# A change to a kernel

A Trainium2 kernel in raw Bass. Each change is traced through the code before it is run; then its result is given, and at the end why.

## The inputs

From the reference program:

~~~python
D_MODEL = 1024
BATCH = 1
SEQ = 1024
DEPTH = 2
N_META = 16
GRID_W = 64
N_MIXERS = 3
RMS_EPS = 1e-6
NA_HEADS = 16
NA_HEAD_DIM = D_MODEL // NA_HEADS
WIN_H = 8
WIN_W = 16
COL_QBLOCK = WIN_W
COL_KBLOCK = 2 * WIN_W
GQA_Q_HEADS = 16
GQA_KV_HEADS = 4
GQA_HEAD_DIM = D_MODEL // GQA_Q_HEADS
Q_BLOCK = 128
ROPE_THETA = 10000.0
ML_HEADS = 4
ML_QK_DIM = D_MODEL // (2 * ML_HEADS)
ML_V_DIM = D_MODEL // ML_HEADS
ML_CHUNK = 64
FFN_RAW = -(-8 * D_MODEL // 3)
FFN_HIDDEN = -(-FFN_RAW // 256) * 256
kernel_name = 'hybrid_natten_gqa_mlstm_encoder'
_drawn_inputs = setup_inputs
def setup_inputs(seed: int = 0) -> dict:
    key = jax.random.key(seed)
    ks = jax.random.split(key, 24)
    f32 = jnp.float32
    n_a = len(range(0, DEPTH, N_MIXERS))
    n_b = len(range(1, DEPTH, N_MIXERS))
    n_c = len(range(2, DEPTH, N_MIXERS))
    def w(k, shape, fan_in):
        return jax.random.normal(k, shape, f32) * (fan_in ** -0.5)
    def gain(k, shape):
        return 1.0 + 0.05 * jax.random.normal(k, shape, f32)
    gqa_cols = (GQA_Q_HEADS + 2 * GQA_KV_HEADS) * GQA_HEAD_DIM
    ml_cols = 2 * ML_HEADS * ML_QK_DIM + 2 * ML_HEADS * ML_V_DIM + 4 * ML_HEADS
    ib = 0.1 * jax.random.normal(ks[15], (n_c, 2, ML_HEADS), f32)
    fb = jnp.linspace(3.0, 6.0, ML_HEADS, dtype=f32) + 0.1 * jax.random.normal(ks[16], (n_c, 2, ML_HEADS), f32)
    c_gate_bias = jnp.stack([ib[:, 0], fb[:, 0], ib[:, 1], fb[:, 1]], axis=1)
    return {
        'x': jax.random.normal(ks[0], (BATCH, SEQ, D_MODEL), f32),
        'meta_tokens': jax.random.normal(ks[1], (N_META, D_MODEL), f32),
        'norm_mix': gain(ks[2], (DEPTH, D_MODEL)),
        'norm_ffn': gain(ks[3], (DEPTH, D_MODEL)),
        'norm_final': gain(ks[4], (D_MODEL,)),
        'a_w_qkv': w(ks[5], (n_a, D_MODEL, 3 * D_MODEL), D_MODEL),
        'a_rel_bias': 0.5 * jax.random.normal(ks[6], (n_a, NA_HEADS, 2 * WIN_H - 1, 2 * WIN_W - 1), f32),
        'a_meta_bias': 0.1 * jax.random.normal(ks[7], (n_a, NA_HEADS, N_META), f32),
        'a_w_o': w(ks[8], (n_a, D_MODEL, D_MODEL), D_MODEL),
        'b_w_qkv': w(ks[9], (n_b, D_MODEL, gqa_cols), D_MODEL),
        'b_q_norm': gain(ks[10], (n_b, GQA_HEAD_DIM)),
        'b_k_norm': gain(ks[11], (n_b, GQA_HEAD_DIM)),
        'b_w_o': w(ks[12], (n_b, D_MODEL, D_MODEL), D_MODEL),
        'c_w_in': w(ks[13], (n_c, D_MODEL, ml_cols), D_MODEL),
        'c_gate_bias': c_gate_bias,
        'c_out_norm': gain(ks[14], (n_c, ML_HEADS * ML_V_DIM)),
        'c_w_o': w(ks[17], (n_c, ML_HEADS * ML_V_DIM, D_MODEL), ML_HEADS * ML_V_DIM),
        'ffn_w1': w(ks[18], (DEPTH, D_MODEL, FFN_HIDDEN), D_MODEL),
        'ffn_w3': w(ks[19], (DEPTH, D_MODEL, FFN_HIDDEN), D_MODEL),
        'ffn_w2': w(ks[20], (DEPTH, FFN_HIDDEN, D_MODEL), FFN_HIDDEN),
    }
def setup_inputs(seed=0):
    import zlib
    import numpy as np
    out = dict(_drawn_inputs(seed))
    spreads = {}
    factors = {'norm_mix': 3.271, 'a_meta_bias': 8.0, 'b_q_norm': 8.0, 'b_k_norm': 8.0}
    for name, (base, spread) in spreads.items():
        noise = np.random.default_rng([zlib.crc32(name.encode()), seed]).standard_normal(out[name].shape)
        drawn = base * np.exp(spread * noise) if base else spread * noise
        out[name] = __import__('jax').numpy.asarray(drawn.astype(out[name].dtype))
    for name, factor in factors.items():
        out[name] = (out[name] * factor).astype(out[name].dtype)
    return out
~~~

## The kernel

This version passes the check below. Parts that the changes do not touch are left out, as marked.

~~~python
from contextlib import ExitStack
import numpy as np
import concourse.bass as bass
from concourse import mybir
from concourse.alu_op_type import AluOpType as ALU
F32 = mybir.dt.float32
F32R = mybir.dt.float32r
BF16 = mybir.dt.bfloat16
ACT = mybir.ActivationFunctionType
AX = mybir.AxisListType
P = 128
D = 1024
# ... lines 13 to 52 left out
KT = 9
# ... lines 54 to 74 left out
OPS = [20, 18]
RING = [4, 3]
SUMS = 8
ITS = FIT - 2
QUADS = 2 * (ITS + 1)
LOADS = [21, 20, 30, 12, 20, 21]
RAWS = 6
A22, A11, A21, A12, S3 = range(5)
ROLES = [[(0, 1, 2, 3, 4), (1, 4, 2, 5, 3)], [(0, 1, 2, 3, 4), (5, 0, 2, 4, 1)]]
DOWN = [(5, 2, 4, 0), (3, 5, 2, 1)]
TAIL = (0, 4, 3, 5)
QBANK = [[(7, 4, 6, 3), (1, 2, 5, 7)], [(0, 1, 2, 7), (5, 3, 6, 4)]]
EBANK = [(5, 2), (0, 6)]
def banks(ap, l=0):
    return ap.rearrange("p (b c) -> p b c", b=BANKS[l][0])
def width(l, c):
    return min(BANKS[l][1], USED[l] - BANKS[l][1] * c)
def build(nc, A, C, out):
    es = ExitStack()
    with es:
        def sem(name):
            return es.enter_context(nc.semaphore(name))
        def sb(name, shape, dt, stack=None):
            return (stack or es).enter_context(nc.sbuf_tensor(name, shape, dt))
        oh_spill = nc.dram_tensor("oh_spill", (P, KC, TP), F32, kind="Internal").ap()
        ol_spill = nc.dram_tensor("ol_spill", (P, KC, TP), F32, kind="Internal").ap()
        h_spill = nc.dram_tensor("h_spill", (P, KC, TP), F32, kind="Internal").ap()
        bias_shifts = nc.dram_tensor("bias_shifts", (CB * (NH * ARR * EW + 1),), F32, kind="Internal").ap()
        shifted = bias_shifts.rearrange("(c n) -> c n", n=NH * ARR * EW + 1)
        bias_rows = bias_shifts[0:CB * NH * ARR * EW].rearrange("(c h a e) -> c h a e", h=NH, a=ARR, e=EW)
        PS = es.enter_context(nc.psum_tensor("PS", [P, 8, 512], F32))
        D0, D1 = 0, 3
        STAT_AT = [D1, D1, 5, D1]
        OB = (5, 3)
        wraw = sb("wraw", [P, 2, 512], F32)
        wh = sb("wh", [P, 2, 512], F32R)
        wl = sb("wl", [P, 2, 512], F32R)
        rstd = sb("rstd", [P, TP], F32)
        ssq = sb("ssq", [P, TP], F32)
        ident = sb("ident", [P, P], F32)
        ones = sb("ones", [P, P], F32)
        gains = sb("gains", [P, 5, KC], F32)
        gnb = sb("gnb", [P, 2], F32)
        ssx = sb("ssx", [P, 9], F32)
        ssv = sb("ssv", [P, 9], F32)
        ssy = sb("ssy", [P, 9], F32)
        sst = sb("sst", [P, 9], F32)
        with ExitStack() as st:
            sb("odd_operands", [P, QW + 2 * TW], F32R, st)
            vg = [sb("vg0", [P, KT, HD], F32, st), sb("vg1", [P, KT, HD], F32, st)]
            rcp = sb("rcp", [P, QB], F32, st)
            sb("uh_rest", [P, KC * TP - QW - 2 * TW - 2 * KT * HD - QB], F32, st)
            sb("odd_queries", [P, QW], F32R, st)
            accp = sb("accp", [P, 2, QB], F32, st)
            accd = sb("accd", [P, 2, QB], F32, st)
            ob2 = sb("ob2", [P, 2, GRID], F32, st)
            ident_r = sb("ident_r", [P, P], F32R, st)
            nmx = sb("nmx", [P, BT], F32R, st)
        with ExitStack() as st:
            c12 = sb("ffn0_block12", [P, 4, CW], F32, st)
            sb("uh_middle", [P, 6 * TP - 4 * CW], F32, st)
            c22_ = sb("ffn0_block22", [P, 4, CW], F32, st)
            sb("uh_end", [P, 2 * TP - 4 * CW], F32, st)
            c11 = sb("ffn0_block11", [P, 4, CW], F32, st)
            sb("ul_middle", [P, 6 * TP - 4 * CW], F32, st)
            c21 = sb("ffn0_block21", [P, 4, CW], F32, st)
        uh = sb("uh", [P, KC, TP], F32R)
        ul = sb("ul", [P, KC, TP], F32R)
        with ExitStack() as st_h:
            h = sb("h", [P, KC, TP], F32, st_h)
            with ExitStack() as st:
                xt = sb("xt", [P, 9, D], F32, st)
                sq_in = sb("sq_in", [P, 2, TP], F32, st)
                graw = sb("graw", [5 * KC, P], F32, st)
            with ExitStack() as st:
                with ExitStack() as st2:
                    sqf1 = sb("sqf1", [P, 2, GRID], F32, st2)
                at1 = sb("at1", [P, 2, GRID], F32, st)
                with ExitStack() as st2:
                    fin = sb("fin", [P, OUTS, D], F32, st2)
                with ExitStack() as st2:
# ... lines 156 to 166 stand in the diff
                    gll = sb("gll", [P, 2, GRID], F32R, st2)
                tsh = sb("tsh", [P, 3, 4, 512], F32R, st)
                tsl = sb("tsl", [P, 3, 4, 512], F32R, st)
            with ExitStack() as st:
                yh = sb("yh", [P, KC, TP], F32R, st)
                yl = sb("yl", [P, KC, TP], F32R, st)
                at0 = sb("at0", [P, 2, TP], F32, st)
                with ExitStack() as st2:
                    u30 = sb("u30", [P, CW], F32, st2)
                    c220 = sb("c220", [P, CW], F32, st2)
                    upraw2 = sb("upraw2", [P, 512], F32, st2)
                sqf0 = sb("sqf0", [P, 2, TP], F32, st)
                upraw0 = sb("upraw0", [P, RAWS - 3, 512], F32, st)
            def rows_of(t, n):
                return t[:, :, :].rearrange("p k t -> p (k t)")[:, 0:KC * n].rearrange("p (k t) -> p k t", k=KC)
            u_hi, u_lo = ([t, y, rows_of(t, T), rows_of(t, GRID)] for t, y in ((uh, yh), (ul, yl)))
            g2h = [[uh[:, 0:2, :], yh[:, 0:2, :]], [ghs, ghl]]
# ... lines 184 to 190 stand in the diff
            wlr = [[wl[:, 0, :], wl[:, 1, :], more(ul, 0), more(ul, 1)], [wl[:, 0, :], wl[:, 1, :], wl2[:, :]]]
            s1s = [ssq[:, 0:CW], ssq[:, 0:512]]
            u2s = [ssq[:, CW:2 * CW], ssq[:, 512:1024]]
            u3s, c22s = [u30[:, :], u3[:, :]], [c220[:, :], c22[:, :]]
            b12, b11, b22, b21 = (bsum[:, i, :, :] for i in range(4))
            blocks = [(c11[:, :, :], c12[:, :, :], c21[:, :, :], c22_[:, :, :]), (b11, b12, b21, b22)]
            def block_of_u(t, j, n, w):
                return t[:, 4 * j:4 * j + 4, w * n:w * n + w]
            def sum_part(l, t, i):
                if l:
                    return t[:, i, :, :]
                return t[:, 2:6, :].rearrange("p k t -> p (k t)")[:, 4 * CW * i:4 * CW * i + 4 * CW].rearrange(
                    "p (k c) -> p k c", c=CW)
            t_hi, t_lo, operands, rest = [], [], [], []
            for l, (xh, xl, th, tl) in enumerate(((yh, yl, uh, ul), (u_hi[3], u_lo[3], tsh, tsl))):
                w = BANKS[l][1]
                t1, t2, t4 = ((sum_part(l, th, i), sum_part(l, tl, i)) for i in range(3))
                t3 = (block_of_u(xh, 0, 1, w), block_of_u(xl, 0, 1, w))
                t_hi.append([t[0] for t in (t1, t2, t3, t4)])
                t_lo.append([t[1] for t in (t1, t2, t3, t4)])
                def of(j, n):
                    return block_of_u(xh, j, n, w), block_of_u(xl, j, n, w)
                operands.append([t4, of(0, 0), t2, t1, t3, of(1, 0), of(1, 1)])
                rest.append([of(0, 2), of(1, 2)] if l == 0 else None)
        with ExitStack() as st:
            pt = sb("pt", [P, 2, 2, 4, 2 * P], F32, st)
            vx = sb("vx", [P, TILES, P], F32, st)
            pm = sb("pm", [P, 2, P], F32, st)
            ohb = sb("ohb", [P, TP], F32R, st)
            sb("h_end", [P, 648], F32, st)
            keys = sb("keys", [P, 2, KN], F32, st)
            q2 = sb("q2", [P, 2, TW], F32, st)
            vals = sb("vals", [P, TP], F32, st)
            sb("vals_end", [P, 4], F32, st)
            pb = sb("pb", [P, 4, 512], F32, st)
            bm = sb("bm", [P, 4, SN], F32, st)
            small = sb("small", [P, 4, 4], F32, st)
            olb = sb("olb", [P, TP], F32R, st)
            mbn = sb("mbn", [P, NH, 2, WC], F32, st)
            maskb = sb("maskb", [P, 2, NJ, WR * WC], BF16, st)
            mb_raw = sb("mb_raw", [P, NH * META], F32, st)
            vt = sb("vt", [P, TILES, P], F32, st)
            biasb = sb("biasb", [P, 2, 2, 2, WR * EW], F32, st)
            bias_table = biasb[0:NH, 0, :, :, :].rearrange("h x y n -> h (x y n)")[:, 0:ARR * EW]
        with ExitStack() as st:
            with ExitStack() as st2:
                sqb = sb("sqb", [P, 2, TP], F32, st2)
                arot = sb("arot", [P, 2, TP], F32, st2)
                cosb = sb("cosb", [P, TP], F32, st2)
                sinb = sb("sinb", [P, TP], F32, st2)
            with ExitStack() as st2:
                pf = sb("pf", [P, PB, 2, QB], F32, st2)
            sb("projection_scratch", [P, 6 * TP + 24], F32, st)
            ks0 = sb("ks0", [P, TW], F32R, st)
            kx0 = sb("kx0", [P, TW], F32R, st)
            with ExitStack() as st2:
                oh = sb("oh", [P, KC, GRID], F32R, st2)
            qc = sb("qc", [P, 2 * NG, GRID], F32, st)
            with ExitStack() as st2:
                ol = sb("ol", [P, KC, GRID], F32R, st2)
            qh0 = sb("qh0", [P, QW], F32R, st)
            qx0 = sb("qx0", [P, QW], F32R, st)
            with ExitStack() as st2:
                sqw = sb("sqw", [P, 2, GRID], F32, st2)
            kvc = sb("kvc", [P, NG, TP], F32, st)
            y_gq = sb("y_gq", [P, QB], F32, st)
            epsx = sb("epsx", [P, QB], F32, st)
            selb = sb("selb", [P, 3, 32], F32, st)
            bcb = sb("bcb", [P, 3, P], F32, st)
            at, sq_ffn, sq_wo = [at0, at1], [sqf0, sqf1], [sqf0, sqw]
            v_gq, r_gq = ssq[:, 0:QB], ssq[:, QB:2 * QB]
            uhf = uh[:, :, :].rearrange("p k t -> p (k t)")
            ulf = ul[:, :, :].rearrange("p k t -> p (k t)")
            qh = [qh0[:, :], uhf[:, 0:QW]]
            qx = [qx0[:, :], ulf[:, 0:QW]]
            ks = [ks0[:, :], uhf[:, QW:QW + TW]]
            kx = [kx0[:, :], uhf[:, QW + TW:QW + 2 * TW]]
        def square_of(k, m, buf):
            if k == 2:
                return (sqf0[:, 0, :], sqf0[:, 1, :], at0[:, 0, :], at0[:, 1, :])[m % 4]
# ... lines 271 to 287 left out
        s_wrd = sem("weight_ready")
# ... lines 289 to 331 left out
        U_NA, U_WO, U_FF, U_GQ = 0, [48, 300], [64, 316], 276
        G_NA, G_GQ = 1, 45
        G_WO, G_FF = [25, G_GQ], [34, G_GQ + 9]
        G_ST = [0, 33, G_GQ - 1, G_FF[1] - 1, G_FF[1] + 10]
        U_S = [U_FF[0] + 8, U_FF[1] + 8]
        U_L = [U_S[0] + OPS[0] * ITS, U_S[1] + OPS[1] * ITS]
# ... lines 338 to 388 left out
        s_sp = sem("head_rstd_spread")
        s_mt = sem("chunk_scaled")
        s_kvm = sem("k_grid_part_scaled")
        s_gsr = sem("qk_root_taken")
        s_grc = sem("qk_rstd_ready")
        s_vgh = sem("gqa_v_by_key")
        s_gqh = sem("gqa_hi_made")
        s_gql = sem("gqa_lo_made")
        s_mx = sem("max_scores_done")
        s_mr = sem("max_taken")
        s_mrow = sem("max_row_spread")
        s_mset = sem("max_row_set")
        s_sc = sem("gqa_scores_done")
        s_gex = sem("gqa_exp_done")
        s_gpv = sem("gqa_pv_done")
        s_gob = sem("gqa_o_made")
        s_gc2 = sem("qk_gains_loaded")
        s_rope = sem("rope_tables_loaded")
        s_gs1 = sem("gqa_hi_parts")
        s_gnb = sem("q_gain_scaled")
        s_sr = sem("silu_scaled")
        s_grcp = sem("gqa_sums_inverted")
        s_pacc = sem("gqa_p_added_by_pool")
        s_dacc = sem("gqa_p_added_by_dve")
        s_sum = sem("gqa_sums_done")
        s_hgt = sem("u_of_ffn1_made")
        s_tt = sem("u_block_sum_made")
        s_tbh = sem("u_block_sum_hi_made")
        s_tl = sem("u_block_sum_ready")
        s_xr = [sem(f"up_raw{i}_loaded") for i in range(RAWS)]
        s_wsum = sem("weight_block_sum_made")
        s_xhi = sem("product_weight_hi_made")
        s_snap = sem("first_product_copied")
        s_u2 = sem("two_products_added")
        s_u3 = sem("three_products_added")
        s_c22 = sem("block22_made")
        s_c21 = sem("block21_made")
        s_c12 = sem("block12_made")
        s_c11 = sem("block11_read")
        s_b22 = sem("gated_block22_made")
        s_ar = sem("gate_row_scaled")
        s_gm = sem("gated_row_made")
        s_dn = sem("down_unit_multiplied")
        s_ha = sem("down_unit_added")
        s_e0 = sem("third_chunk_row0_read")
        s_e1 = sem("third_chunk_row1_read")
        block = es.enter_context(nc.Block())
        @block.sync
        def _(sp):
            def fetch(n, slot, src):
                if not (isinstance(n, int) and n < 2):
                    sp.wait_ge(s_wrd, n - 1)
                if len(src.shape) == 4:
                    dst = wraw[:, slot, :].rearrange("p (k s c) -> p k s c", s=2, c=HD)
                    sp.dma_start(dst[:, :, 0, :], src[:, :, 0, :]).then_inc(s_rawk[slot], 16)
                    sp.dma_start(dst[:, :, 1, :], src[:, :, 1, :]).then_inc(s_raw[slot], 16)
                    return
                dst = wraw[:, slot, 0:src.shape[1] * P].rearrange("p (k c) -> p k c", c=P)
                sp.dma_start(dst, src).then_inc(s_raw[slot], 16)
            def fetch_chunk(n, w, c0):
                for j in range(2):
                    fetch(n + j, j, w[:, 4 * j:4 * j + 4, bass.ds(c0, P)])
            def fetch_products(l):
                w, ops, us, ul_ = [w_1[l], w_3[l]], OPS[l], U_S[l], U_L[l]
                def block_of(r, need, q, i, e, b, j):
                    sp.wait_ge(s_wrd, need)
                    sp.dma_start(rb[l][r].rearrange("p (k c) -> p k c", c=P),
                                 w[q][:, 4 * j:4 * j + 4, bass.ds(2 * P * i + (2 * P * e + P * b), P)]).then_inc(s_xr[r], 16)
                def down(r, need, i, e, d):
                    sp.wait_ge(s_wrd, need)
                    sp.dma_start(rb[l][r].rearrange("p (k c) -> p k c", c=2 * P),
                                 w_2[l][:, bass.ds(2 * i + 2 * e, 2), 2 * P * d:2 * P * d + 2 * P]).then_inc(s_xr[r], 16)
                def first(n, i, e, sums_done=None):
                    r = ROLES[0][0]
                    if sums_done is not None:
                        sp.wait_ge(s_wrd, n - 1)
                    block_of(r[A22], n + (op(l, 0, 11) - ops), 0, i, e, 1, 1)
                    if sums_done is not None:
                        sp.wait_ge(s_wrd, n)
                    block_of(r[A11], n + (op(l, 0, 14) - ops), 0, i, e, 0, 0)
# ... lines 469 to 474 stand in the diff
                    down(d[3], n + op(l, 0, 3), i, 0, 3)
                    down(d[1], n + op(l, 0, 4), i, 0, 1)
                    down(d[2], n + op(l, 0, 5), i, 0, 2)
                    block_of(r[A22], n + op(l, 0, 7), 1, i, 1, 1, 1)
                    block_of(r[A12], n + op(l, 0, 8), 1, i, 1, 0, 1)
                    block_of(r[A21], n + op(l, 0, 9), 1, i, 1, 1, 0)
                    block_of(r[A11], n + op(l, 0, 10), 1, i, 1, 0, 0)
# ... lines 482 to 488 stand in the diff
                    first(ops * i + (us + ops), i, 2)
                    down(DOWN[0][0], ops * i + (us + ops), i, 1, 0)
                others(ul_ - ops, ITS - 1)
                first(ul_, ITS, 1)
                r, d = ROLES[1][1], DOWN[1]
                block_of(r[A22], ul_, 1, ITS, 1, 1, 1)
                block_of(r[A11], ul_ + op(l, 1, 3), 1, ITS, 1, 0, 0)
                block_of(r[A21], ul_ + op(l, 1, 4), 1, ITS, 1, 1, 0)
                block_of(r[A12], ul_ + op(l, 1, 5), 1, ITS, 1, 0, 1)
                for j, o in enumerate((7, 10, 11, 12)):
                    down(d[j], ul_ + op(l, 1, o), ITS, 0, j)
                for j, o in enumerate((14, 14, 15, 16)):
                    down(TAIL[j], ul_ + op(l, 1, o), ITS, 1, j)
            def fetch_wo(l, m0=0):
                with sp.Fori(m0, KC) as m:
                    fetch_chunk(2 * m + U_WO[l], w_o[l], P * m)
            def load_bias(p):
                if p < 2:
                    sp.wait_ge(s_brow, 32)
                else:
                    sp.wait_ge(s_bm, 34 * (p - 1))
                for x in range(2):
                    for r in range(HR):
                        a0 = (7 if x else 11) - r
                        sp.dma_start(biasb[CB * r:CB * r + CB, p % 2, :, x, :],
                                     bias_rows[:, 2 * p:2 * p + 2, a0:a0 + WR, :]
                                     .rearrange("c h a e -> c h (a e)")).then_inc(s_bload[p % 2], 16)
            sp.dma_start(ident[:, :], C["ident"]).then_inc(s_id, 16)
            for f in range(2):
                cols = slice(512 * f, 512 * f + 512)
                for i in range(8):
                    sp.dma_start(xt[:, i, cols], x_g[:, HR * i:HR * i + HR, cols]
                                 ).then_inc(s_xl2[i // 2] if f else s_xl[i], 16)
                    if i == 5:
                        fetch(f, f, w_qkv[:, 4 * f:4 * f + 4, 0:P])
                if f == 0:
                    sp.dma_start(xt[0:META, 8, :], A["meta_tokens"]).then_inc(s_xl[8], 16)
            sp.wait_ge(s_bfill, 16)
            sp.wait_ge(s_id, 16)
            sp.dma_start(shifted[:, 0:NH * ARR * EW].rearrange("c (h n) -> h c n", h=NH),
                         bias_table.rearrange("h (b n) -> h b n", b=1).to_broadcast([NH, CB, ARR * EW])
                         ).then_inc(s_brow, 16)
            sp.dma_start(shifted[:, NH * ARR * EW:NH * ARR * EW + 1], ident[0:CB, P - 1:P],
                         allow_slow_non_contiguous=True).then_inc(s_brow, 16)
            sp.dma_start(maskb[:, :, :, :], C["mask"]).then_inc(s_na, 16)
            sp.dma_start(mb_raw[:, :], A["a_meta_bias"].rearrange("a h m -> a (h m)")
                         .partition_broadcast(P)).then_inc(s_na, 16)
            fetch_chunk(2, w_qkv, D)
            load_bias(0)
            fetch_chunk(4, w_qkv, 2 * D)
            fetch_chunk(6, w_qkv, P)
            load_bias(1)
            for p in range(NPAIR - 1):
                fetch_chunk(6 * p + 8, w_qkv, D + P * (p + 1))
                fetch_chunk(6 * p + 10, w_qkv, 2 * D + P * (p + 1))
                if p + 2 < NPAIR:
                    fetch_chunk(6 * p + 12, w_qkv, P * (p + 2))
                    load_bias(p + 2)
            fetch_chunk(U_WO[0], w_o[0], 0)
            sp.wait_ge(s_un, U_WO[0] - 1)
            for k in range(KC - 1):
                if k == 4:
                    sp.wait_ge(s_un, U_WO[0])
                    fetch_chunk(U_WO[0] + 2, w_o[0], P)
                sp.wait_ge(s_osp0, 32 * (k + 1))
                sp.dma_start(uh[:, k, :].bitcast(F32), oh_spill[:, k, :]).then_inc(s_xl[k], 16)
                sp.dma_start(ul[:, k, :].bitcast(F32), ol_spill[:, k, :]).then_inc(s_xl[k], 16)
            fetch_wo(0, 2)
            fetch_products(0)
            def fetch_item(i):
                g, c = divmod(i, 3)
                if c < 2:
                    fetch_chunk(U_GQ + 2 * i, w_qkv_b, 2 * P * g + P * c)
                    return
                for j in range(2):
                    fetch(U_GQ + 2 * i + j, j, w_kv[:, 4 * j:4 * j + 4, :, bass.ds(HD * g, HD)])
            def turn(i):
                sp.wait_ge(s_qraw, i + 1)
                if i >= 2:
                    sp.wait_ge(s_ra, i - 1)
# ... lines 569 to 607 left out
        def _(po):
# ... lines 609 to 617 left out
            def split_pair(n, half, w=512, kv=None):
                if kv is not None:
# ... lines 620 to 769 left out
            def p_sum(n, kt):
                first = KT * n
                po.wait_ge(s_gex, 2 * (first + kt + 1))
                if kt == 1:
                    if n:
                        po.wait_ge(s_dacc, DADD * (n - 1) + 2)
                    nc.gpsimd.tensor_tensor(accp[:, :, :], pf[:, first % PB, :, :], pf[:, (first + 1) % PB, :, :],
# ... lines 777 to 779 left out
                nc.gpsimd.tensor_tensor(accp[:, :, :], accp[:, :, :], pf[:, (first + kt) % PB, :, :],
# ... lines 781 to 819 left out
        def _(pe):
            def unit(n, slot, set_, xh, xl, ks_, first, last, l=0, ur=None, done=True, mixed=False):
                nb, cw = BANKS[l]
                pe.wait_ge(s_wrd, n + 1)
                for i, k in enumerate(ks_):
                    w0 = P * (k % 4)
                    a, b = wh[:, slot, w0:w0 + P], wl[:, slot, w0:w0 + P]
                    if ur is not None:
                        pe.wait_ge(s_ur, ur + k + 1)
                    for ti, (w, x) in enumerate(((a, xh), (a, xl), (b, xh))):
                        for c in range(nb):
                            mm = nc.tensor.matmul(
                                PS[:, set_ + c, 0:width(l, c)], w, x[k][:, c * cw:c * cw + width(l, c)],
                                start=(first and i == 0 and ti == 0),
# ... lines 834 to 871 left out
            def ffn(l):
                ub, gb, us, ring = U_FF[l], G_FF[l], U_S[l], RING[l]
# ... lines 874 to 890 left out
                def quad(n, o, last, t, q, wait_a, wait_e):
# ... lines 892 to 894 left out
                    if q == 0:
                        pe.wait_ge(s_tl, 4 * l + 2)
# ... lines 897 to 913 left out
                    if q == 0:
                        pe.wait_ge(s_tl, 4 * l + 3)
                    pe.wait_ge(s_wrd, n + o4)
                    product(o4, xs[3], c, True).then_inc(s_un, 1)
                    if q == 0:
                        pe.wait_ge(s_tl, 4 * l + 4)
# ... lines 920 to 978 left out
                with pe.Fori(0, ITS) as i:
                    n = OPS[l] * i + us
# ... lines 981 to 1402 left out
        def _(act):
# ... lines 1404 to 1424 left out
            def ffn(l):
                gb, us, ring = G_FF[l], U_S[l], RING[l]
# ... lines 1427 to 1456 left out
                def rest_of_first_quad(n, i, last, s, l21, l12):
# ... lines 1458 to 1462 left out
                    act.wait_ge(s_tl, 4 * l + 4)
# ... lines 1464 to 1487 left out
                act.wait_ge(s_tl, 4 * l + 2 - l)
                first_two(us, 1, 1)
                act.wait_ge(s_df, gb + 2)
                silu(0)
                act.wait_ge(s_un, us - 1)
                block_hi(2)
                with act.Fori(0, ITS) as i:
                    n, s = OPS[l] * i + us, SUMS * i + sums
# ... lines 1496 to 1833 left out
        def _(dve):
# ... lines 1835 to 1883 left out
            def ffn(l):
                ub, gb, us, nops = U_FF[l], G_FF[l], U_S[l], OPS[l]
# ... lines 1886 to 1903 left out
                def block_lo(i, src, c):
                    dve.wait_ge(s_tbh, 4 * l + c)
                    tt(t_lo[l][i], src, t_hi[l][i].bitcast(F32), ALU.subtract, s_tl)
# ... lines 1907 to 1989 left out
                with dve.Fori(0, ITS) as i:
                    n = nops * i + us
# ... lines 1992 to 2304 left out
            def sum_last_full(n):
                first = KT * n
                dve.wait_ge(s_gex, 2 * (first + KT - 1))
                if n:
                    dve.wait_ge(s_sum, 2 * n)
                nc.vector.tensor_tensor(accd[:, :, :], pf[:, (first + KT - 3) % PB, :, :],
                                        pf[:, (first + KT - 2) % PB, :, :], ALU.add).then_inc(s_dacc, 1)
# ... lines 2312 to 2436 left out
~~~

## The check

Each version is built for the chip and then run in the instruction-level simulator with its race detector on. The run must end, and the outputs must be finite and agree with the reference within bounds. A version can fail by a data race, a semaphore race, a deadlock, NaN or inf, wrong values, a read of memory that it has not written, or a refusal by the build. The simulator fills memory that was never written with NaN and refuses most reads of bytes that still belong to an earlier tile. The race detector takes semaphore waits and drains, with what follows from them, as order. Queue order serves between TensorE's matmuls and transposes, except in the row-tile case below; on another engine it does not order a compute instruction's write after an earlier compute instruction's read, whatever the distance. It also counts as data races, when nothing orders them, two engines on one PSUM bank and 32-partition quadrant, reads included; two matmuls from different row tiles of one tiling mode into one bank and quadrant; and two Pool instructions in which different Q7 cores both read or both write the same 16 partitions, the cores being counted from each operand's start partition. A wait on an engine's compute instruction covers its earlier compute instructions. Most reads of SBUF or PSUM bytes last written under another tensor's name are refused, padding included.

## Change 1, to the kernel above

~~~diff
--- before.py
+++ after.py
@@ -156,11 +156,12 @@
                     bsum = sb("bsum", [P, 4, 4, 512], F32, st2)
                 ghs = sb("ghs", [P, 2, GRID], F32R, st)
                 gls = sb("gls", [P, 2, GRID], F32R, st)
+                upraw_a = sb("upraw_a", [P, 2, 512], F32, st)
+                wh2 = sb("wh2", [P, 512], F32R, st)
+                wl2 = sb("wl2", [P, 512], F32R, st)
+                upraw_b = sb("upraw_b", [P, 2, 512], F32, st)
                 u3 = sb("u3", [P, 512], F32, st)
                 c22 = sb("c22", [P, 512], F32, st)
-                wh2 = sb("wh2", [P, 512], F32R, st)
-                wl2 = sb("wl2", [P, 512], F32R, st)
-                upraw = sb("upraw", [P, RAWS - 2, 512], F32, st)
                 with ExitStack() as st2:
                     hg = sb("hg", [P, KC, GRID], F32, st2)
                     ghl = sb("ghl", [P, 2, GRID], F32R, st2)
@@ -184,7 +185,7 @@
             g2l = [[ul[:, 0:2, :], yl[:, 0:2, :]], [gls, gll]]
             wraws = [wraw[:, 0, :], wraw[:, 1, :]]
             rb = [wraws + [upraw2[:, :]] + [upraw0[:, i, :] for i in range(RAWS - 3)],
-                  wraws + [upraw[:, i, :] for i in range(RAWS - 2)]]
+                  wraws + [t[:, i, :] for i in range(2) for t in (upraw_a, upraw_b)]]
             def more(t, i):
                 return t[:, 6:8, :].rearrange("p k t -> p (k t)")[:, 512 * i:512 * i + 512]
             whr = [[wh[:, 0, :], wh[:, 1, :], more(uh, 0), more(uh, 1)], [wh[:, 0, :], wh[:, 1, :], wh2[:, :]]]
@@ -469,6 +470,8 @@
                     if sums_done is not None:
                         sp.wait_ge(s_tl, sums_done)
                     block_of(r[A21], n + (op(l, 0, 15) - ops), 0, i, e, 1, 0)
+                    if sums_done is not None:
+                        sp.wait_ge(s_tl, 4 * l + 2)
                     block_of(r[A12], n + (op(l, 0, 16) - ops), 0, i, e, 0, 1)
                 def others(n, i):
                     r, d = ROLES[0][1], DOWN[0]
@@ -482,7 +485,7 @@
                 for b in (1, 0):
                     fetch_chunk(U_FF[l] + 4 * (1 - b), w_1[l], P * b)
                     fetch_chunk(U_FF[l] + 4 * (1 - b) + 2, w_3[l], P * b)
-                first(us, 0, 1, 4 * l + 2)
+                first(us, 0, 1, 4 * l + 2 - l)
                 down(DOWN[0][0], us, 0, 0, 0)
                 with sp.Fori(0, ITS - 1) as i:
                     others(ops * i + us, i)
~~~

### Trace

1. The hunks, in order.
 - Allocation: `upraw` [P,4,512] is removed. `upraw_a` [P,2,512] is added before `wh2`, `wl2`, and `upraw_b` [P,2,512] after them; `u3` and `c22` move to the end.
 - `rb[1]`: raw slots 2..5 become a0, b0, a1, b1.
 - `first`: a wait `s_tl >= 4*l + 2` is added before the A12 load, when `sums_done` is given.
 - The call passes `4 * l + 2 - l`: 2 for layer 0 (unchanged) and 5 for layer 1 (was 6).

2. Space and addresses. Counting floats after `at1` (2*GRID = 2048), `bsum` sat in an `st2` that closes before `ghs`, so the later names lie over it. `bsum` is 4*4*512 = 8192, at 2048..10240. By `b12, b11, b22, b21`, b12 is 2048..4096, b11 4096..6144, b22 6144..8192 and b21 8192..10240.
 - Before: ghs 2048, gls 4096, u3 6144, c22 6656, wh2 7168, wl2 7680, upraw 8192..10240.
 - After: ghs and gls stay, upraw_a 6144..7168, wh2 7168, wl2 7680, upraw_b 8192..9216, u3 9216, c22 9728..10240.
 The total is the same, and `hg` and what follows do not move. No space question remains.

3. Slot count: `RAWS` is 6. The comprehension gives i=0: a0, b0; i=1: a1, b1, so four slots after two `wraws`. Each is [P,512] F32, the shape that `rb[l][r].rearrange` and the down view (2 x 256) need. The dtype matches the old one.

4. First loads of layer 1, roles `(0, 1, 2, 3, 4)`. A22 goes to slot 0 and A11 to slot 1, both in `wraw`. A21 goes to slot 2 = a0, inside b22, after `s_tl >= 5`. A12 goes to slot 3 = b0, inside b21, after `s_tl >= 6`. Previously both went to b21 after 6. Is b22 already free at 5, one sum earlier?

5. Evidence on b22. ACT has `act.wait_ge(s_tl, 4 * l + 2 - l)` before `first_two(us, 1, 1)`, again 5 in layer 1. That call has no printed unit wait before it, while `block_hi(2)` later waits on `s_un`. With ring 3, this points to the third slot, `wh2`, which lies in b22 (row 2). So the passing code appears to overwrite b22 after 5. The increment comes from `block_lo`, a DVE subtract whose source is a raw sum. The Trainium skill gives VectorE a strict FIFO queue, and the check lets a wait on an engine's instruction cover its earlier ones, so the value 5 covers all earlier DVE reads of b22.

6. Could another b22 read come after 5 and be ordered for ACT but not for SP? ACT may also have waited on `s_tt`, which SP does not. A raw sum that reads b22 issued after the first `block_lo`, or by Pool, would then expose a0. The order of the four raw sums is left out, so this stays open.

7. b21: is it free for b0? SP waits for 6, exactly the old guard on the whole of `upraw`. The following `down(DOWN[0][0], us, 0, 0, 0)` writes slot 5 = b1, also in b21, and follows that wait on SP. Closed.

8. Slot 4 = a1 in b22 has role `S3` in the first quad, so it holds a weight block sum rather than a load. In the usual seven-product scheme its sum combines A11 with A21, so its maker needs the A21 load, issued after 5; a1 then inherits a0's guard. The old place was b21, guarded by 6. The maker's own lines are left out.

9. `u3` and `c22` move from b22 to b21. Their values are made from products. PE has `pe.wait_ge(s_tl, 4 * l + 2)` in `quad` at q = 0, so the products feeding them come after 6. A write to 9216..10240 inherits that order. Each name is written before its read.

10. Deadlock: SP now stops between A21 and A12 instead of before A21. The DVE work giving `s_tl` 6 could not need A21 before, since A21 was only issued after 6. SP waits on nothing new in kind. In layer 0 the added wait for 2 repeats one just met, and in the loop `first(..., i, 2)` has no `sums_done`, so no stale wait is added.

11. Later trips: `others` uses slots 4, 5, 2, 3 with unchanged `s_wrd` thresholds. Reuse is by slot index and all four buffers remain disjoint, so the old reuse order carries over. `s_xr[r]` still counts per slot, so no semaphore count changes. In the tail, slots 0, 4, 3, 5 likewise alias nothing live.

12. Weighing: the riskiest access is the DMA of A21 into a0 after `s_tl >= 5`. ACT's matching wait of 5 supports it, with step 6 as the residual way to a data race. The slot order a, b, a, b places the early A21 and S3 in b22 and the later A12 and first down load in b21, which matches the two guards. The forecast is a pass.

Verdict before the run: it passes the check (chance of passing: 75 in 100).

### Result

The version passed the check. It also gave the right result on a Trainium2 chip.

## Why change 1 passed

A near version failed with a data race:

~~~text
RaceCondition: Single-core race (core 0)
WRITE(upraw_b) without proper synchronization with prior op READ(bsum) which is DVE instruction #1636, but this WRITE is only synchronized with DVE instructions through #1635. The current op is SDMA packets on HWDGE queue of SP (qSPDynamicHW) engines 0,1,2,3,4,5,6,7,8,9,10,11,12,13,14,15 (#514 on engine 0).
Prior Instruction I-18966 : DVE TensorTensor wait:S[u_block_sum_hi_made]>=7 out=[dt.float32r@tsl_set+4096:[[6144, 128], [1, 2048]]] in=[dt.float32@bsum_set+6144:[[8192, 128], [1, 2048]], dt.float32@tsh_set+4096:[[6144, 128], [1, 2048]]] op=AluOpType.subtract  update:S[u_block_sum_ready]++1
[cut]
~~~

From that version to this one:

~~~diff
--- before.py
+++ after.py
@@ -186,5 +186,5 @@
             wraws = [wraw[:, 0, :], wraw[:, 1, :]]
             rb = [wraws + [upraw2[:, :]] + [upraw0[:, i, :] for i in range(RAWS - 3)],
-                  wraws + [t[:, i, :] for t in (upraw_a, upraw_b) for i in range(2)]]
+                  wraws + [t[:, i, :] for i in range(2) for t in (upraw_a, upraw_b)]]
             def more(t, i):
                 return t[:, 6:8, :].rearrange("p k t -> p (k t)")[:, 512 * i:512 * i + 512]
@@ -471,4 +471,6 @@
                         sp.wait_ge(s_tl, sums_done)
                     block_of(r[A21], n + (op(l, 0, 15) - ops), 0, i, e, 1, 0)
+                    if sums_done is not None:
+                        sp.wait_ge(s_tl, 4 * l + 2)
                     block_of(r[A12], n + (op(l, 0, 16) - ops), 0, i, e, 0, 1)
                 def others(n, i):
~~~

The risky place is `b21`, the last quarter of `bsum`. `upraw_b` now lies over its first half, and a DVE subtract still reads it when SP starts the layer-1 product loads.

The call passes `4 * l + 2 - l`, so A21 is issued after `s_tl` reaches 5. In the near version the slots ran a0, a1, b0, b1 and no later `s_tl` wait followed in `first`. A21 and A12 went to `upraw_a`. The next load, `down(DOWN[0][0], us, 0, 0, 0)`, goes to slot 5, `upraw_b` row 1, with only a `s_wrd` wait. That is likely the SP write in the message.

The message names the other side: DVE #1636 reads `bsum_set+6144` for 2048 elements, which is exactly `b21`, while SP was synchronized only through #1635.

Here slot 3 is b0 and slot 5 is b1, and `sp.wait_ge(s_tl, 4 * l + 2)`, which is 6, stands on SP before both. #1636 itself updates `u_block_sum_ready`, and the clean run fits 6 covering it. A21 goes to a0 in `b22`, for which 5 was enough.

The deciding rule comes from the check and the message: a wait orders a DMA write only after the DVE instructions it covers. The kernel before the change held the same place by waiting for 6 before A21.

The trace in hindsight. The forecast was right. Step 7 decided it: `b21` is written only after 6, and it includes the `down` load to slot 5, the one that likely raced in the near version.

Step 11 is false in "`others` uses slots 4, 5, 2, 3". By `DOWN[0]` and `ROLES[0][1]`, its loads go to 0, 2, 4, 1, 5, 2, 4; slot 3 there is the `S3` role and is not loaded. The conclusion stands.

Step 5 inferred the safety of `b22` from a left-out `first_two`, and steps 6 and 8 rested on left-out sum code. The simulator's clean run settles step 6's doubt for the checker; the chip run gave the right result.

To carry over. When a load buffer is laid over a dying operand and its wait is lowered, map every slot to the quarter it covers and check that each DMA, including a later one with no wait of its own on that semaphore, follows the value covering that quarter's last read.
